# A change to a kernel

A Trainium2 kernel in Tile. Each change is traced through the code before it is run; then its result is given, and at the end why.

## The inputs

From the reference program:

~~~python
D_MODEL = 1024
BATCH = 1
SEQ = 256
DEPTH = 2
ATT_HEADS = 8
ATT_HEAD_DIM = 64
ATT_WIDTH = ATT_HEADS * ATT_HEAD_DIM
IDX_HEADS = 4
IDX_DIM = 64
TOPK_MAX = 256
Q_BLOCK = 128
M_HEADS = 4
M_HEAD_DIM = 128
M_WIDTH = M_HEADS * M_HEAD_DIM
CHUNK = 128
CONV_K = 4
D_FF = 2816
ROPE_THETA = 10000.0
EPS = 1e-6
IN_SIZES = (ATT_WIDTH, ATT_HEAD_DIM, ATT_HEAD_DIM, IDX_HEADS * IDX_DIM, IDX_DIM, IDX_HEADS, 2 * M_WIDTH, M_WIDTH, M_WIDTH, M_HEADS, M_HEADS)
IN_COLS = ATT_WIDTH + 2 * ATT_HEAD_DIM + IDX_HEADS * IDX_DIM + IDX_DIM + IDX_HEADS + 4 * M_WIDTH + 2 * M_HEADS
HEAD_DIM = 64
BLOCK_Q = 128
NEG_INF = -1e30
NORM_EPS = 1e-6
DA_HEADS = 4
DA_QK = DA_HEADS * 2 * HEAD_DIM
DA_V = DA_HEADS * 2 * HEAD_DIM
GRID_W = 64
NA_HEADS = 4
NA_WIDTH = NA_HEADS * HEAD_DIM
NA_WIN_ROWS = 8
NA_WIN_COLS = 16
DIL_CONFIGS = ((128, 1), (512, 4), (2048, 16))
DIL_GROUPS = 3
DIL_HEADS = 4
DIL_WIDTH = DIL_GROUPS * DIL_HEADS * HEAD_DIM
DIL_OUT = DIL_HEADS * HEAD_DIM
def setup_inputs(seed=0):
    out = dict(first_inputs(seed))
    for name, value in second_inputs(seed + 1).items():
        if name != "x":
            out[name + "_2"] = value
    return out
def setup_inputs(seed=0):
    import zlib
    import numpy as np
    out = dict(_drawn_inputs(seed))
    spreads = {}
    factors = {'conv_b': 3.434,
     'q_norm': 4.907,
     'k_norm': 5.29,
     'm_norm': 2.984,
     'ffn2_norm': 2.941,
     'mix_norm_g_2': 8.0,
     'ffn_norm_g_2': 4.126,
     'da_lambda_2': 5.318,
     'da_subln_g_2': 8.0,
     'na_rpb_2': 8.0,
     'router_group_b_2': 8.0,
     'router_expert_b_2': 6.783,
     'final_norm_g_2': 2.836}
    for name, (base, spread) in spreads.items():
        noise = np.random.default_rng([zlib.crc32(name.encode()), seed]).standard_normal(out[name].shape)
        drawn = base * np.exp(spread * noise) if base else spread * noise
        out[name] = jnp.asarray(drawn.astype(out[name].dtype))
    for name, factor in factors.items():
        out[name] = (out[name] * factor).astype(out[name].dtype)
    return out
~~~

## The kernel

This version passes the check below. Parts that the changes do not touch are left out, as marked.

~~~python
import math
from contextlib import ExitStack
import numpy as np
import concourse.bass as bass
import concourse.tile as tile
from concourse import mybir
F32 = mybir.dt.float32
F32R = mybir.dt.float32r
BF16 = mybir.dt.bfloat16
AF = mybir.ActivationFunctionType
ALU = mybir.AluOpType
S = 256
D = 1024
KT = 8
DFF = 2816
EPS = 1e-6
RING = 5
SPL = 4
BIG = 7
LA = 2
ADA_STEPS = KT + 4
CO = {}
CW = [0, 0, 0]
for _n, _w, _i in (("ident", 128, 0), ("cos2", 128, 1), ("sin2", 128, 1), ("cmask", 256, 1), ("cm_kq", 128, 1),
# ... lines 25 to 27 left out
    CW[_i] += _w
def token_order():
    return np.arange(S).reshape(S // 4, 4).T.reshape(-1)
def constants():
    out = [np.zeros((128, w), np.float32) for w in CW]
    def put(n, a):
        i, o, w = CO[n]
        out[i][:a.shape[0], o:o + w] = a
# ... lines 36 to 53 left out
    cos, sin = np.tile(np.cos(ang[order]).T, (4, 1)), np.tile(np.sin(ang[order]).T, (4, 1))
# ... lines 55 to 65 left out
    put("iota", np.tile(np.arange(64, dtype=np.float32), (128, 2)))
    put("sel4", np.repeat(np.eye(4, dtype=np.float32), 128, axis=1))
    return out
def ap(t, off, dims):
    return bass.AP(tensor=t.tensor, offset=t.offset + off, ap=[list(d) for d in dims])
class Ctx:
    pass
def setup(es, tc, aps):
# ... lines 74 to 77 left out
    c.const = es.enter_context(tc.tile_pool(name="const", bufs=1))
    c.ring = es.enter_context(tc.tile_pool(name="ring", bufs=RING))
    c.spl = es.enter_context(tc.tile_pool(name="spl", bufs=SPL))
    c.xh = c.const.tile([128, KT, S], F32R, name="xh")
    c.xl = c.const.tile([128, KT, S], F32R, name="xl")
    ps = es.enter_context(tc.tile_pool(name="ps", bufs=1, space=bass.MemoryType.PSUM, reuse_waits="tile"))
    c.bank = lambda tag="wk": ps.tile([128, 512], F32, name=tag, bufs=4 if tag == "acc" else 2)
    turn = iter(())
    def either():
        nonlocal turn
        t = next(turn, None)
        if t is None:
            turn = iter(("ax",))
            t = "wk"
        return c.bank(t)
    c.either = either
    load_consts(c, 0, c.const)
    c.ones = c.const.tile([128, 1], F32, name="ones")
    nc.vector.memset(c.ones, 1.0)
    c.nhalf = c.const.tile([128, 32], F32, name="nhalf")
    nc.gpsimd.memset(c.nhalf, -0.5)
    return c
def load_consts(c, i, pool):
    t = pool.tile([128, CW[i]], F32, name=f"cst{i}")
# ... lines 102 to 105 left out
    elif i == 1:
# ... lines 107 to 111 left out
        c.zero4 = pool.tile([4, 128], F32, name="zero4")
        c.nc.gpsimd.memset(c.zero4, 0.0)
    else:
        c.cosf = cv("cosf")
        c.sinf = cv("sinf").rearrange("p (a s) -> p a s", a=2)
        c.dmask = cv("dmask").rearrange("p (t s) -> p t s", t=2)
        c.below16 = pool.tile([128, 128], BF16, name="below16")
        c.nc.vector.tensor_copy(c.below16, cv("below"))
        c.ones16 = pool.tile([128, 1], BF16, name="ones16")
        c.nc.vector.memset(c.ones16, 1.0)
        c.iota = cv("iota")
def mm(c, out, lhsT, rhs, start, stop):
    c.nc.tensor.matmul(out, lhsT, rhs, start=start, stop=stop, skip_group_check=True)
class WStream:
    def __init__(self, c, items):
        self.c, self.items = c, items
        self.ready, self.loaded, self.pos = [], [], 0
        self.then, self.end = None, len(items)
        self.more, self.turn, self.ahead = None, 0, LA
    def load(self, n=1):
        c = self.c
        while n and self.pos < self.end:
            srcs, a, b, step = self.items[self.pos]
            self.pos += 1
            n -= 1
            raw = c.ring.tile([128, 2048], F32, name="raw")
            for src, r0, r1, c0, c1 in srcs:
                c.nc.sync.dma_start(raw[:, :a * b].rearrange("p (a b) -> p a b", a=a)[:, r0:r1, c0:c1], src)
            self.loaded.append((raw, a, b, step))
            if self.then:
                self.then()
    def fill(self, n):
        nc = self.c.nc
        while len([r for r in self.ready if type(r) is tuple]) < n and (self.loaded or self.pos < self.end):
            if not self.loaded:
                self.load()
            raw, a, b, step = self.loaded.pop(0)
            if not step:
                self.ready.append(raw)
                continue
            for r in range(0, a, step):
                o, e = r * b, step * b
                self.turn ^= 1
                pool = self.more if self.more and self.turn else self.c.spl
                pair = pool.tile([128, 2048], F32R, name="pair")
                hi, lo = pair[:, 0:1024], pair[:, 1024:2048]
                nc.scalar.copy(hi[:, :e], raw[:, o:o + e])
                nc.vector.tensor_sub(lo[:, :e], raw[:, o:o + e], hi[:, :e])
                self.ready.append((hi, lo))
    def deeper(self, pool, ahead):
        self.more, self.ahead = pool, ahead
    def get(self):
        self.fill(self.ahead + 1)
        return self.ready.pop(next(i for i, r in enumerate(self.ready) if type(r) is tuple))
    def get_raw(self):
        n = self.ahead + 1
        while all(type(r) is tuple for r in self.ready):
            self.fill(n)
            n += 1
        return self.ready.pop(next(i for i, r in enumerate(self.ready) if type(r) is not tuple))
class Side:
    def __init__(self):
        self.tasks = []
    def add(self, g):
        self.tasks.append(g)
        return g
    def tick(self, n=1):
        for _ in range(n):
            for g in list(self.tasks):
                try:
                    next(g)
                except StopIteration:
                    self.tasks.remove(g)
    def drain(self, g=None):
        while self.tasks if g is None else g in self.tasks:
            self.tick()
def pipe(units, width=2):
    units, active, free = list(units), [], True
# ... lines 190 to 202 left out
def sum_squares(c, eng, ssum, sqs):
    nc = c.nc
    for b in range(4):
        sq = ssum if b == 0 else sqs[b % len(sqs)]
        nc.scalar.square(sq, c.x[:, 2 * b:2 * b + 2])
        if b:
            eng.tensor_add(ssum, ssum, sq)
        yield
class Scaled:
    def __init__(self, c, g):
        self.c, self.g, self.wait = c, g, []
    def done(self, k):
        c = self.c
        c.nc.scalar.activation(c.xh[:, k], c.x[:, k], AF.Copy, scale=self.g[:, k:k + 1])
        self.wait.append(k)
        self.low(2)
    def low(self, left):
        c = self.c
        while len(self.wait) > left:
            k = self.wait.pop(0)
            c.nc.vector.scalar_tensor_tensor(c.xl[:, k], c.x[:, k], self.g[:, k:k + 1], c.xh[:, k], op0=ALU.mult, op1=ALU.subtract)
    def pe(self):
        pass
    def end(self):
        self.low(0)
def norm_steps(c, pool, ssum):
# ... lines 229 to 233 left out
    rc = pool.tile([128, 2], F32, name="rc", bufs=1)
# ... lines 235 to 240 left out
    r = pool.tile([128, S], F32, name="rstd", bufs=1)
    nc.scalar.copy(r, p[:, :S])
    yield rc, r
def ffn_items(wg, wu, wd, extra=()):
    np_ = DFF // 256
    gu = lambda w, p: ([(w[:, p * 256:(p + 1) * 256].rearrange("(k p) c -> p k c", p=128), 0, 8, 0, 256)], 8, 256, 4)
    dn = lambda p: ([(wd[p * 256:(p + 1) * 256, :].rearrange("(k p) c -> p k c", p=128), 0, 2, 0, 1024)], 2, 1024, 1)
    out = []
    for p in range(np_):
        out += [gu(wg, p)] + ([dn(p - 2)] if p > 1 else []) + [gu(wu, p)]
    out += [dn(np_ - 2), dn(np_ - 1)]
    when = ada_ticks()
    for r in reversed(range(len(extra))):
        out.insert(when[(r // 4) * ADA_STEPS + 2 * (r % 4)] // 2 + 1, extra[r])
    return out
def ada_ticks():
    a, b, n = 11, 6 * (DFF // 256) - 4, 3 * ADA_STEPS
    return [a + (b - a) * i // n for i in range(n)]
def ffn(c, ws, pre, extra, xo=None):
    nc, tc = c.nc, c.tc
    NP = DFF // 256
    with ExitStack() as es:
        pool = es.enter_context(tc.tile_pool(name="ffn", bufs=2, reuse_waits="tile"))
        c.ada_tmp = (pool.tile([128, 1024], F32, name="adapart", bufs=1), pool.tile([64, 512], F32, name="adarow", bufs=1))
        ssum = pool.tile([128, 2, S], F32, name="ssum", bufs=1)
        squares = sum_squares(c, nc.gpsimd, ssum, [pool.tile([128, 2, S], F32, name="sq") for _ in range(2)])
        hs = {}
        count, when = 0, ada_ticks()
        def tick():
            nonlocal count
            next(squares, None)
            if count == 2:
                next(squares, None)
            for _ in range(when.count(count)):
                next(extra, None)
            count += 1
# ... lines 277 to 294 left out
        def gate(p):
            gt = pool.tile([128, 512], F32, name="gt")
            nc.vector.tensor_mul(v(gt), v(g_.pop(p)), rstd[:, None, :].to_broadcast([128, 2, S]))
            nc.scalar.activation(gt, gt, AF.Silu)
            return gt
        def up(p, gt):
            ut = pool.tile([128, 512], F32, name="ut", bufs=1)
            nc.vector.tensor_mul(v(ut), v(u_.pop(p)), rstd[:, None, :].to_broadcast([128, 2, S]))
            nc.vector.tensor_mul(ut, ut, gt)
            hh = pool.tile([128, 512], F32R, name="hh", bufs=3)
            hl = pool.tile([128, 512], F32R, name="hl", bufs=3)
            nc.scalar.copy(hh, ut)
            nc.vector.tensor_sub(hl, ut, hh)
            hs[p] = (hh, hl)
        def down(p):
            hh, hl = hs.pop(p)
            for f in range(2):
                hi, lo = ws.get()
                sl = slice(f * 256, f * 256 + 256)
                for m in range(8):
                    o = acc[m // 2][:, (m % 2) * 256:(m % 2) * 256 + 256]
                    w = slice(m * 128, m * 128 + 128)
                    mm(c, o, hi[:, w], hh[:, sl], p == 0 and f == 0 and m % 2 == 0, False)
                    mm(c, o, hi[:, w], hl[:, sl], False, False)
                    mm(c, o, lo[:, w], hh[:, sl], False, False)
                tick()
        def last():
            hh, hl = hs.pop(NP - 1)
            w2 = [ws.get() for _ in range(2)]
# ... lines 324 to 347 left out
        one = pool.tile([128, 1], F32, name="one", bufs=1)
        nc.scalar.activation(one, c.ones, AF.Silu)
        rstd = next(norm)[1]
# ... lines 351 to 362 left out
NEG = -3.0e38
GONE = -3.4028e38
FAR = -1.0e30
# ... lines 366 to 370 left out
    rows = lambda h: slice(h * 512, h * 512 + 512)
    rr = lambda s: s.rearrange("(k p) c -> p k c", p=128)
    def tok(c0):
        return [([(rr(w[rows(h), c0:c0 + 512]), 0, 4, 0, 512)], 4, 512, 2) for h in range(2)]
# ... lines 375 to 416 left out
def pe_t(c, out, in_):
    n = in_.shape[0]
    c.nc.tensor.transpose(out, in_, c.ident[:n, :n])
def swapped(t, dims_before, off=0):
    return bass.AP(tensor=t.tensor, offset=t.offset + off + 32,
                   ap=[list(t.ap[0])] + [list(d) for d in dims_before] + [[-32, 2], [1, 32]])
def mixer1(c, ws, pre, par):
# ... lines 424 to 427 left out
    with tc.tile_pool(name="mix1", bufs=1, reuse_waits="tile") as pool:
        T = lambda shape, name, bufs=1, dt=F32: pool.tile(shape, dt, name=name, bufs=bufs)
        def T4(shape, rest=None):
            t = pool.tile([128, 1024], F32, name="s4", bufs=3)
            n = int(np.prod(shape))
            return t[:, :n]
        P = lambda n: par[:, P1[n][0]:P1[n][0] + P1[n][1]]
# ... lines 435 to 444 left out
        rc, rstd = next(norm)
# ... lines 446 to 453 left out
        def index():
# ... lines 455 to 492 left out
            for t in range(2):
                n = 128 * (t + 1)
                R = T4((4, 256)).rearrange("p (h s) -> p h s", h=4)
# ... lines 496 to 522 left out
        def mgates(res):
            gi = T([128, 2, 8], "gi")
            nc.vector.tensor_add(gi, tb[:, :, 452:460], P("gate_b")[:, None, :].to_broadcast([128, 2, 8]))
            G = T([128, 10, S], "s10")[0:4]
# ... lines 527 to 595 left out
        hs = T([128, 2, 4], "hs")
# ... lines 597 to 624 left out
        def heads(j):
# ... lines 626 to 653 left out
            PT = []
# ... lines 655 to 669 left out
        def attention():
            yield from queries()
            while idx in side.tasks:
                yield
            yield from pipe(heads(j) for j in range(4))
        at = side.add(attention())
# ... lines 676 to 705 left out
        SC = 0.25 * 128 ** -0.5
        sT = []
        Z = T([128, 10, S], "s10").rearrange("p a s -> p (a s)")
        z4 = lambda i: Z[:, i * 512:i * 512 + 512].rearrange("p (h l) -> p h l", h=4)
        C = Z[:, 1536:1536 + 520].rearrange("p (h d) -> p h d", h=4)
# ... lines 711 to 823 left out
def ada_items(w, u):
    return [([(w[k * 256:k * 256 + 256, u * 1024:u * 1024 + 1024].rearrange("(k p) c -> p k c", p=128), 0, 2, 0, 1024)], 2, 1024, 0)
            for k in range(4)]
def silu_c(c, pool, cc):
    nc = c.nc
    cs = pool.tile([128, 8], F32, name="cs", bufs=1)
    nc.scalar.activation(cs, cc, AF.Tanh, scale=0.5)
    nc.vector.scalar_tensor_tensor(cs, cs, 1.0, cc, op0=ALU.add, op1=ALU.mult)
    nc.vector.tensor_scalar(cs, cs, 0.5, None, op0=ALU.mult)
    return cs
def ada(c, ws, cs, part, row, u, par, mod):
    nc = c.nc
    P = lambda n: par[:, P2[n][0]:P2[n][0] + P2[n][1]]
# ... lines 837 to 861 left out
    def halves(base):
        for a in range(2):
            for m in range(4):
                o.extend(range(base + m * 64 + a * 32, base + m * 64 + a * 32 + 32))
# ... lines 866 to 882 left out
def mixer2_items(w, pa_, pn, pd, wout):
# ... lines 884 to 888 left out
    G = 4608
    def proj(mp):
        cs = slice(mp * 256, mp * 256 + 256)
        return ([(rr(pa_[:, cs]), 0, 4, 0, 256), (rr(pn[:, cs]), 4, 6, 0, 256), (rr(pd[:, cs]), 6, 8, 0, 256)], 8, 256, 4)
# ... lines 893 to 900 left out
            out.append(dn(mp - 1))
    return out + [dn(3)]
class Sums:
    def __init__(self, c, pool, extra=None):
        self.c, self.extra = c, extra
        self.ss = pool.tile([128, 2, 3], F32, name="ss", bufs=1)
        self.rc = pool.tile([128, 2], F32, name="rc", bufs=1)
        self.ready, self.seen, self.pt = [], set(), None
    def done(self, k):
        self.ready.append(k)
    def pe(self):
        c, nc = self.c, self.c.nc
        if self.ready and not self.pt:
            self.pt = [c.bank(n) for n in ("ax", "ax", "wk", "wk")]
        for k in self.ready:
            for t in range(2):
                pe_t(c, self.pt[2 * t + k // 4][:, (k % 4) * 128:(k % 4) * 128 + 128], c.x[:, k, t * 128:t * 128 + 128])
            if self.extra:
                self.extra(k)
            self.seen.add(k)
            for i, (a, n) in enumerate(((0, 4), (4, 2), (6, 2))):
                if k in range(a, a + n) and self.seen >= set(range(a, a + n)):
                    junk = c.xl.rearrange("p k s -> p (k s)")
                    for t in range(2):
                        nc.scalar.activation(junk[:, 0:n * 128], self.pt[2 * t + a // 4][:, (a % 4) * 128:(a % 4 + n) * 128],
                                             AF.Square, accum_out=self.ss[:, t, i:i + 1])
        self.ready = []
    def end(self):
        self.pe()
    def rstd(self):
        nc, rc = self.c.nc, self.rc
        nc.vector.tensor_reduce(rc, self.ss, axis=mybir.AxisListType.X, op=ALU.add)
        nc.vector.tensor_scalar(rc, rc, 1.0 / D, EPS, op0=ALU.mult, op1=ALU.add)
        nc.gpsimd.tensor_tensor(rc, rc, self.c.nhalf[:, 0:2], op=ALU.pow)
        return rc
def token_row(c, rc):
    p = c.bank("acc")
    for t in range(2):
        mm(c, p[:, t * 128:t * 128 + 128], rc[:, t:t + 1].to_broadcast([128, 128]), c.ident, True, True)
    return p[:, 0:S]
def norm_mod(c, sums, tmp, G, shift):
    nc = c.nc
    rrow = token_row(c, sums.rstd())
    hs = {}
    for k in range(KT + 1):
        if k < KT:
            hs[k] = tmp()
            nc.vector.scalar_tensor_tensor(hs[k], c.x[:, k], G[:, k:k + 1], rrow, op0=ALU.mult, op1=ALU.mult)
            nc.scalar.activation(c.xh[:, k], hs[k], AF.Identity, bias=shift[:, k:k + 1])
        if k:
            nc.vector.scalar_tensor_tensor(c.xl[:, k - 1], hs.pop(k - 1), shift[:, k - 1:k], c.xh[:, k - 1],
                                           op0=ALU.add, op1=ALU.subtract)
def split(c, hi, lo, src):
    c.nc.scalar.copy(hi, src)
    c.nc.vector.tensor_sub(lo, src, hi)
def mixer2_gain(c, pool, l, par, mod):
    G = pool.tile([128, 8], F32, name=f"G{l}", bufs=1)
    c.nc.vector.scalar_tensor_tensor(G, mod[:, 8:16], 1.0, par[:, P2["mix_g"][0]:P2["mix_g"][0] + 8], op0=ALU.add, op1=ALU.mult)
    return G
def diff_consts(c, pool, par, lam_init):
    nc = c.nc
    T = lambda shape, name: pool.tile(shape, F32, name=name, bufs=1)
    P = lambda n: par[:, P2[n][0]:P2[n][0] + P2[n][1]]
# ... lines 964 to 974 left out
def mixer2(c, ws, sums, pre, par, mod, bias_ap, G, lam_init, after_att, prepare):
# ... lines 976 to 982 left out
    keep = es.enter_context(tc.tile_pool(name="m2k", bufs=1, reuse_waits="tile"))
    oh, ol = {}, {}
    for n, k in (("a", 4), ("n", 2), ("d", 2)):
        oh[n] = keep.tile([128, k, S], F32R, name="oh" + n)
        ol[n] = keep.tile([128, k, S], F32R, name="ol" + n)
    gts = {}
    def gate_items(mp):
        for b in range(3):
            g = gts[mp, b] = keep.tile([128, 512], F32, name="gate", bufs=6)
            proj_feat(c, ws, tick, lambda p: nc.scalar.activation(g, p, AF.Tanh, scale=0.5))
    with tc.tile_pool(name="m2a", bufs=1, reuse_waits="tile") as pool:
        T = lambda shape, name, bufs=1, dt=F32: pool.tile(shape, dt, name=name, bufs=bufs)
        norm_mod(c, sums, lambda: T([128, 512], "e", 6)[:, 0:S], G, mod[:, 0:8])
        lam, gs = diff_consts(c, pool, par, lam_init)
        def rot(name, scale):
            def done(p):
                p = p.rearrange("p (a s) -> p a s", a=2)
                r = T([128, 2, S], "rot", 10)
                u = T([128, 2, S], "nm", 3)
                ps = bass.AP(tensor=p.tensor, offset=p.offset + S, ap=[list(p.ap[0]), [-S, 2], [1, S]])
                nc.vector.scalar_tensor_tensor(r, p, scale, c.cosf[:, None, :].to_broadcast([128, 2, S]),
                                               op0=ALU.mult, op1=ALU.mult)
                nc.vector.scalar_tensor_tensor(u, ps, scale, c.sinf, op0=ALU.mult, op1=ALU.mult)
                nc.vector.tensor_add(r, r, u)
                have[name] = r
            proj_feat(c, ws, tick, done)
        def values(name):
            def done(ps):
                v = T([128, 2, 512], name[0:1] + "v", 1 if name == "av" else 2)
                nc.scalar.copy(v[:, 0], ps[0])
                nc.vector.tensor_copy(v[:, 1], ps[1])
                have[name] = v
            proj_tok(c, ws, 512, tick, done)
        def plain(name, scale):
            def done(p):
                r = T([128, 2, S], "rot", 10)
                nc.scalar.activation(r.rearrange("p a s -> p (a s)"), p, AF.Copy, scale=scale)
                have[name] = r
            proj_feat(c, ws, tick, done)
        have = {}
        def wait(*names):
            while not all(n in have for n in names):
                yield
        def diff(g):
            yield from wait(("q", g), ("k", g))
            yield
            q, k = have["q", g], have["k", g]
# ... lines 1030 to 1045 left out
            for m in range(4):
# ... lines 1047 to 1050 left out
                if m == 1:
                    yield
            yield from wait("av")
            yield "next"
            PT = []
# ... lines 1056 to 1098 left out
        def dilated(t):
            yield from wait(*[(n, g) for n in "qk" for g in range(2, 5)])
            lg = [pa() for _ in range(4)]
            ts = slice(t * 128, t * 128 + 128)
# ... lines 1103 to 1116 left out
            for h in range(4):
# ... lines 1118 to 1120 left out
                if h == 1:
                    yield
            yield from wait("v0", "v1")
            yield "next"
            nc.vector.reciprocal(sm, sm)
            PT = []
# ... lines 1127 to 1153 left out
        def neigh(j):
            yield from wait("qn", "kn")
            if not nab:
                for h in range(4):
# ... lines 1158 to 1183 left out
            PT = []
# ... lines 1185 to 1201 left out
        SQ = 0.125
        at = side.add(pipe([diff(0), diff(1), dilated(0), dilated(1), neigh(0), neigh(1)]))
# ... lines 1204 to 1218 left out
    def merge(mp):
# ... lines 1220 to 1237 left out
        mh = keep.tile([128, 512], F32R, name="mh", bufs=2)
        ml = keep.tile([128, 512], F32R, name="ml", bufs=2)
# ... lines 1240 to 1242 left out
    def down(mp, mh, ml):
        for f in range(2):
            hi, lo = ws.get()
            sl = slice(f * 256, f * 256 + 256)
            for m in range(8):
                o = acc[m // 2][:, (m % 2) * 256:(m % 2) * 256 + 256]
                w = slice(m * 128, m * 128 + 128)
                mm(c, o, hi[:, w], mh[:, sl], mp == 0 and f == 0 and m % 2 == 0, False)
                mm(c, o, hi[:, w], ml[:, sl], False, False)
                mm(c, o, lo[:, w], mh[:, sl], False, False)
    def last(mh, ml):
        w2 = [ws.get() for _ in range(2)]
        for b in range(4):
# ... lines 1256 to 1279 left out
def na_bias(rpb):
    H = rpb.shape[0]
    pos = np.arange(S)
    r, cl = pos // 64, pos % 64
    lo = np.clip(cl - 8, 0, 48)
    dr = r[None, :] - r[:, None] + 7
    dc = cl[None, :] - cl[:, None] + 15
    ok = (cl[None, :] >= lo[:, None]) & (cl[None, :] < lo[:, None] + 16)
    b = rpb[:, dr, np.where(ok, dc, 0)]
    b = np.where(ok[None], b, np.float32(-1.0e30)).astype(rpb.dtype)
    b = b[:, token_order()][:, :, token_order()]
    return np.ascontiguousarray(b.reshape(H, 2, 128, S).transpose(2, 0, 1, 3))
NE = 32
CAP = 64
I32 = mybir.dt.int32
U32 = mybir.dt.uint32
class ExpertSlots:
    def __init__(self, c, w1, w3, w2, big):
        self.c = c
        self.w = (w1, w3, w2)
        u, d = [[[(n, e, i) for i in range(m)] for e in range(NE)] for n, m in (("u", 4), ("d", 2))]
        seq = list(u[0])
        for e in range(1, NE - 1):
            seq += u[e] + d[e - 1]
        self.seq = seq + d[NE - 2] + u[NE - 1] + d[NE - 1]
        b = [big] * BIG
        turn = [c.ring] * RING + [c.spl] * SPL + b
        n, rest = divmod(len(self.seq) - BIG, len(turn))
        self.pools = b + turn * n + ([c.spl] * SPL + b)[:rest]
        self.slots = len(turn)
        self.tiles, self.pos, self.used = {}, 0, 0
    def fetch(self, kind, e, i, t):
        nc = self.c.nc
        w1, w3, w2 = self.w
        if kind == "u":
            v = t.rearrange("p (k a c) -> p k a c", k=2, a=2)
            for a, w in enumerate((w1, w3)):
                nc.sync.dma_start(v[:, :, a], w[e, i * 256:i * 256 + 256].rearrange("(k p) c -> p k c", p=128))
        else:
            nc.sync.dma_start(t.rearrange("p (k c) -> p k c", k=2),
                              w2[e, i * 256:i * 256 + 256].rearrange("(k p) c -> p k c", p=128))
    def pump(self, limit=None):
        n = self.used + (self.slots if limit is None else limit)
        while self.pos < min(n, len(self.seq)):
            pool = self.pools[self.pos]
            t = pool.tile([128, 2048], F32R, name="pair").bitcast(F32) if pool is self.c.spl else pool.tile([128, 2048], F32, name="raw")
            self.fetch(*self.seq[self.pos], t)
            self.tiles[self.seq[self.pos]] = t
            self.pos += 1
    def one(self):
        self.pump(min(self.pos + 1, BIG))
    def get(self, kind, e, i):
        t = self.tiles.pop((kind, e, i))
        return t
    def done(self, n=1):
        self.used += n
        self.pump()
def expert_up(c, p, x, slots, others=iter(())):
    for k in range(KT):
        if k and k % 2 == 0:
            next(others, None)
        v = slots(k // 2).rearrange("p (k a c) -> p k a c", k=2, a=2)
        for h in range(2):
            mm(c, p[64 * h:64 * h + 64, :].rearrange("p (a c) -> p a c", a=2), x[:, k],
               v[:, k % 2, :, 256 * h:256 * h + 256], k == 0, k == KT - 1)
def expert_act(c, pool, p):
    s = pool.tile([128, 256], F32, name="sg", bufs=2)
    c.nc.scalar.activation(s, p[:, 0:256], AF.Silu)
    h = pool.tile([128, 256], F32, name="hm", bufs=2)
    c.nc.vector.tensor_mul(h, s, p[:, 256:512])
    return h
def expert_t(c, pool, h):
    p = c.either()
    for b in range(2):
        pe_t(c, p[:, b * 128:b * 128 + 128], h[:, b * 128:b * 128 + 128])
    t = pool.tile([128, 2, 128], F32, name="ht", bufs=2)
    c.nc.scalar.copy(t, p[:, 0:256].rearrange("p (b s) -> p b s", b=2))
    return t
def expert_down(c, pool, ht, slots):
    p = c.either()
    for r in range(4):
        v = slots(r // 2).rearrange("p (k c) -> p k c", k=2)
        for f in range(2):
            mm(c, p[64 * f:64 * f + 64, :], ht[:, r % 2, 64 * (r // 2):64 * (r // 2) + 64],
               v[:, r % 2, 512 * f:512 * f + 512], r == 0, r == 3)
    y = pool.tile([128, 512], F32, name="y", bufs=3)
    c.nc.vector.tensor_copy(y, p)
    return y
def scatter(c, acc, y, st, first, last):
    for f in range(4):
        for h in range(2):
            k = 4 * h + f
            r = slice(64 * h, 64 * h + 64)
            mm(c, acc[k // 2][:, (k % 2) * 256:(k % 2) * 256 + 256], y[r, f * 128:f * 128 + 128], st[r, :],
               first and f % 2 == 0, last)
def weighted(c, pool, posf, wf):
    p = c.either()
    for t in range(2):
        w = pool.tile([128, 128], F32, name="gw", bufs=2)
        c.nc.vector.tensor_scalar(w, c.iota, posf(t), wf(t), op0=ALU.is_equal, op1=ALU.mult)
        pe_t(c, p[:, t * 128:t * 128 + 128], w)
    st = pool.tile([128, S], F32, name="st", bufs=3)
    c.nc.scalar.copy(st, p[:, 0:S])
    return st
def affine(c, on_act, out, in_, scale, shift):
    if on_act:
        c.nc.scalar.activation(out, in_, AF.Identity, scale=scale, bias=shift)
    else:
        c.nc.vector.tensor_scalar(out, in_, scale, shift, op0=ALU.mult, op1=ALU.add)
def router_weights(c, pool, par, mod, wr, rcol, G):
    nc = c.nc
    P = lambda n: par[:, P2[n][0]:P2[n][0] + P2[n][1]]
    nc.vector.scalar_tensor_tensor(G, mod[:, 32:40], 1.0, P("ffn_g"), op0=ALU.add, op1=ALU.mult)
    p = c.either()
    for k in range(KT):
        mm(c, p[:, 0:36], mod[:, 24 + k:25 + k].to_broadcast([128, 128]), wr[:, k], k == 0, k == KT - 1)
    nc.vector.tensor_add(rcol, p[:, 0:36], P("rb"))
    nc.vector.tensor_mul(wr, wr, G[:, :, None].to_broadcast([128, KT, 36]))
class Routed(Sums):
    def __init__(self, c, pool, wr):
        super().__init__(c, pool, self.route)
        self.wr, self.logits, self.n = wr, None, 0
    def route(self, k):
        c = self.c
        if self.logits is None:
            self.logits = c.bank("acc")
        for t in range(2):
            mm(c, self.logits[:, t * 36:t * 36 + 36], c.x[:, k, t * 128:t * 128 + 128], self.wr[:, k],
               self.n == 0 and t == 0, self.n == KT - 1)
        self.n += 1
def moe(c, pool, es_, sums, pre, mod, rcol, G, more, ahead, over):
    nc, tc = c.nc, c.tc
    pw = c.either
    T = lambda shape, name, bufs=1, dt=F32: pool.tile(shape, dt, name=name, bufs=bufs)
    X = mybir.AxisListType.X
    V = nc.vector
# ... lines 1416 to 1418 left out
    rc, pt, pl = sums.rstd(), sums.pt, sums.logits
    L = T([128, 2, 36], "L")
# ... lines 1421 to 1425 left out
    def onehot(v, n, name):
        m = T([128, 2], name + "m")
        V.tensor_reduce(m, v, axis=X, op=ALU.max)
        mb = m[:, :, None].to_broadcast([128, 2, n])
        e = T([128, 2, n], name + "e")
        V.tensor_tensor(e, v, mb, op=ALU.is_equal)
        V.scalar_tensor_tensor(e, e, -64.0, c.iota[:, None, 0:n].to_broadcast([128, 2, n]), op0=ALU.mult, op1=ALU.add)
        f = T([128, 2], name + "f")
        V.tensor_reduce(f, e, axis=X, op=ALU.min)
        V.tensor_tensor(e, e, f[:, :, None].to_broadcast([128, 2, n]), op=ALU.is_equal)
        return e, m
# ... lines 1437 to 1461 left out
    def lows(b):
        for t in range(2):
            o = slice(b * 512, b * 512 + 512)
            V.scalar_tensor_tensor(hl[:, t, o], pt[2 * t + b], rc[:, t:t + 1], hh[:, t, o], op0=ALU.mult, op1=ALU.subtract)
# ... lines 1466 to 1469 left out
    def onehots(g):
        r = []
        for t in range(2):
            o = T([128, 4, CAP], "Gt", 4, F32R)
            V.tensor_tensor(o, c.iota[:, None, 0:CAP].to_broadcast([128, 4, CAP]),
                            pos[:, t, 4 * g:4 * g + 4, None].to_broadcast([128, 4, CAP]), op=ALU.is_equal)
            r.append(o)
        return r
    def gather(gt, n, xe):
        per = 512 // n
        for b in range(KT // per):
            p = pw()
            for j in range(per):
                k = b * per + j
                o = p[:, j * n:(j + 1) * n]
                for t in range(2):
                    g = gt[t].rearrange("p e s -> p (e s)") if n == 256 else gt[t]
                    mm(c, o, hh[:, t, k * 128:k * 128 + 128], g, j == 0 and t == 0, False)
                    mm(c, o, hl[:, t, k * 128:k * 128 + 128], g, False, t == 1)
            for j in range(per):
                k = b * per + j
                affine(c, j % 2, xe[:, k], p[:, j * n:(j + 1) * n], G[:, k:k + 1], shift[:, k:k + 1])
            yield
# ... lines 1493 to 1507 left out
    V.tensor_mul(w2, d, w1)
    wm = T([128, 2, 32], "wm")
    V.tensor_mul(f32(oh[0]), f32(oh[0]), w1[:, :, None].to_broadcast([128, 2, 32]))
    V.tensor_mul(f32(oh[1]), f32(oh[1]), w2[:, :, None].to_broadcast([128, 2, 32]))
    V.tensor_add(wm, f32(oh[0]), f32(oh[1]))
    acc = [c.bank("acc") for _ in range(4)]
    xe = {0: T([128, KT, 256], "xe", 2)}
    first = gather(gt, 256, xe[0])
    next(first)
    next(first)
    nxt = iter(())
    hms, sts, ys = {}, {}, {}
    def finish(e):
        ht = expert_t(c, pool, hms.pop(e))
        if e - 1 in ys:
            yield from spread(e - 1)
        dt_ = [es_.get("d", e, i) for i in range(2)]
        ys[e] = expert_down(c, pool, ht, lambda i: dt_[i])
        es_.done(2)
    def spread(e):
        scatter(c, acc, ys.pop(e), sts.pop(e), e == 0, e == NE - 1)
        yield
    every = lambda g: [None for _ in g]
    for e in range(NE):
        if e % 4 == 0 and e + 4 < NE:
            gt = onehots(e // 4 + 1)
            xe[e // 4 + 1] = T([128, KT, 256], "xe", 2)
            nxt = gather(gt, 256, xe[e // 4 + 1])
        if e == NE - 1:
            every(finish(e - 1))
            first = spread(e - 1)
        tiles = [es_.get("u", e, i) for i in range(4)]
        up = pw()
        expert_up(c, up, xe[e // 4][:, :, (e % 4) * CAP:(e % 4 + 1) * CAP], lambda i: tiles[i], first)
        es_.done(4)
        sts[e] = weighted(c, pool, lambda t: pos[:, t, e:e + 1], lambda t: wm[:, t, e:e + 1])
        hms[e] = expert_act(c, pool, up)
        next(nxt, None)
        if 0 < e < NE - 1:
            every(finish(e - 1))
    more()
    every(finish(NE - 1))
    ahead()
    every(spread(NE - 1))
    over(acc, mosti, pos, wm)
    for k in (0, 4, 1, 5, 2, 6, 3, 7):
        V.scalar_tensor_tensor(c.x[:, k], acc[k // 2][:, (k % 2) * 256:(k % 2) * 256 + 256], mod[:, 40 + k:41 + k],
                               c.x[:, k], op0=ALU.mult, op1=ALU.add)
        pre.done(k)
    pre.end()
def overflow(c, pool, big, w1, w3, w2, acc, mosti, pos, wm, mod, G):
    nc, tc = c.nc, c.tc
    hh = c.xh.rearrange("p k s -> p (k s)").rearrange("p (t d) -> p t d", t=2)
    hl = c.xl.rearrange("p k s -> p (k s)").rearrange("p (t d) -> p t d", t=2)
    n = nc.values_load(mosti[0:1, 0:1], min_val=0, max_val=S)
    with tc.If(n > CAP):
        with tc.For_i(0, NE, 1) as e:
            tiles = [big.tile([128, 2048], F32, name="raw") for _ in range(6)]
            for i in range(4):
                v = tiles[i].rearrange("p (k a c) -> p k a c", k=2, a=2)
                for a, w in enumerate((w1, w3)):
                    nc.sync.dma_start(v[:, :, a], w[bass.ds(e, 1), i * 256:i * 256 + 256].rearrange("o (k p) c -> p (o k) c", p=128))
            for i in range(2):
                nc.sync.dma_start(tiles[4 + i].rearrange("p (k c) -> p k c", k=2),
                                  w2[bass.ds(e, 1), i * 256:i * 256 + 256].rearrange("o (k p) c -> p (o k) c", p=128))
            for r in range(1, S // CAP):
                pr = pool.tile([128, 2], F32, name="pr", bufs=2)
                nc.vector.tensor_scalar(pr, pos[:, :, 0], -float(CAP * r), None, op0=ALU.add)
                p = c.either()
                gt = []
                for t in range(2):
                    g = pool.tile([128, 4, CAP], F32R, name="Gt", bufs=4)[:, 0]
                    nc.vector.tensor_scalar(g, c.iota[:, 0:CAP], pr[:, t:t + 1], None, op0=ALU.is_equal)
                    gt.append(g)
                for k in range(KT):
                    o = p[:, k * CAP:(k + 1) * CAP]
                    for t in range(2):
                        mm(c, o, hh[:, t, k * 128:k * 128 + 128], gt[t], k == 0 and t == 0, False)
                        mm(c, o, hl[:, t, k * 128:k * 128 + 128], gt[t], False, t == 1)
                xe = pool.tile([128, KT, 256], F32, name="xe", bufs=2)[:, :, 0:CAP]
                for k in range(KT):
                    affine(c, k % 2, xe[:, k], p[:, k * CAP:(k + 1) * CAP], G[:, k:k + 1], mod[:, 24 + k:25 + k])
                up = c.either()
                expert_up(c, up, xe, lambda i: tiles[i])
                ht = expert_t(c, pool, expert_act(c, pool, up))
                y = expert_down(c, pool, ht, lambda i: tiles[4 + i])
                st = weighted(c, pool, lambda t: pr[:, t:t + 1], lambda t: wm[:, t, 0:1])
                scatter(c, acc, y, st, False, True)
            for a in (pos, wm):
                tmp = pool.tile([128, 2, 32], F32, name="shift", bufs=2)
                nc.vector.tensor_copy(tmp[:, :, 0:31], a[:, :, 1:32])
                nc.vector.tensor_copy(a[:, :, 0:31], tmp[:, :, 0:31])
PG = dict(ffn1=0, mix=16, ffn2=32, final=48, c=56)
def program(tc, a):
    nc = tc.nc
    with ExitStack() as es:
        c = setup(es, tc, a)
        K = c.const
        fs = es.enter_context(ExitStack())
        pool = fs.enter_context(tc.tile_pool(name="first", bufs=1, side="right", reuse_waits="tile"))
        c.x = pool.tile([128, KT, S], F32, name="x0")
        g = K.tile([128, 64], F32, name="gains")
        nc.sync.dma_start(g, a["gains"])
        for b in range(4):
            nc.sync.dma_start(c.x[:, 2 * b:2 * b + 2], a["x"][:, 2 * b:2 * b + 2])
        gain = lambda n, l=0: g[:, PG[n] + 8 * l:PG[n] + 8 * l + 8]
        par2 = [K.tile([128, P2W], F32, name=f"par2_{l}") for l in range(2)]
        mod = [K.tile([128, 48], F32, name=f"mod{l}") for l in range(2)]
# ... lines 1616 to 1623 left out
        for l in range(2):
            items += mixer2_items(a["w_in_2"][l], a["w_proj_a_2"][l], a["w_proj_n_2"][l], a["w_proj_d_2"][l], a["w_out_2"][l])
            ends.append(len(items))
        ws = WStream(c, items)
        ws.end = ends[0]
        par1 = [pool.tile([128, P1W], F32, name="par1", bufs=1)]
# ... lines 1630 to 1634 left out
        def ada_steps(j):
            for l in range(2 if j == 3 else 0):
                m2c.append(mixer2_gain(c, second, l, par2[l], mod[l]))
            for l, u in units[3 * j:3 * j + 3]:
                yield from ada(c, ws, cs, *c.ada_tmp, u, par2[l], mod[l])
        pre = Scaled(c, gain("ffn1"))
# ... lines 1641 to 1643 left out
        for l in range(2):
            if l:
                par1 = [pool.tile([128, P1W], F32, name="par1", bufs=1)]
            nc.gpsimd.dma_start(par1[0], a["par1"][l])
            ffn(c, ws, Scaled(c, gain("mix", l)), ada_steps(2 * l))
            mixer1(c, ws, Scaled(c, gain("ffn2", l)), par1[0])
            pre, xo = Scaled(c, gain("ffn1", 1)), None
            if l:
                second = es.enter_context(tc.tile_pool(name="second", bufs=1, reuse_waits="tile"))
                xo = second.tile([128, KT, S], F32, name="x2")
                load_consts(c, 2, second)
                wr = second.tile([128, 2, KT, 36], F32, name="wr")
                nc.gpsimd.dma_start(wr, a["w_router"])
                rg = [second.tile([128, KT], F32, name=f"rg{i}") for i in range(2)]
                rcol = [second.tile([128, 36], F32, name=f"rcol{i}") for i in range(2)]
                pre = Sums(c, second)
            ffn(c, ws, pre, ada_steps(2 * l + 1), xo)
        fs.close()
        for l in range(2):
            w1, w3, w2 = (a[n][l] for n in ("expert_w1_2", "expert_w3_2", "expert_w2_2"))
            with ExitStack() as le:
                st = {}
                def open_slots():
                    big = le.enter_context(tc.tile_pool(name="big", bufs=BIG, side="right", reuse_waits="tile"))
                    st["big"] = big
                    st["ex"] = ExpertSlots(c, w1, w3, w2, big)
                    ws.then = st["ex"].one
                routed = Routed(c, second, wr[:, l])
                mixer2(c, ws, pre, routed, par2[l], mod[l], a["na_bias"][l], m2c[l], 0.8 - 0.6 * math.exp(-0.3 * l), open_slots,
                       lambda: router_weights(c, second, par2[l], mod[l], wr[:, l], rcol[l], rg[l]))
                ws.then = None
                st["ex"].pump()
                with tc.tile_pool(name="moe", bufs=1, reuse_waits="tile") as pool:
                    def more():
                        ws.end = ends[-1]
                        ws.load(RING)
                    pre = Sums(c, second)
                    moe(c, pool, st["ex"], routed, pre, mod[l], rcol[l], rg[l], more, lambda: ws.fill(LA + 1),
                        lambda *r: overflow(c, pool, st["big"], w1, w3, w2, *r, mod[l], rg[l]))
        with tc.tile_pool(name="last", bufs=2, reuse_waits="tile") as pool:
            rrow = token_row(c, pre.rstd())
            for b in range(4):
                y = pool.tile([128, 2, S], F32, name="yo")
                for i in range(2):
                    k = 2 * b + i
                    nc.vector.scalar_tensor_tensor(y[:, i], c.x[:, k], gain("final")[:, k:k + 1], rrow, op0=ALU.mult, op1=ALU.mult)
                nc.sync.dma_start(a["out"][:, 2 * b:2 * b + 2], y)
def lay_out(v):
    c_ = np.ascontiguousarray
    rows = lambda t: np.broadcast_to(t.reshape(1, -1), (128, t.size))
    cols = lambda t: t.reshape(-1, 128).T
    halves = lambda t: np.concatenate([t[32:], t[:32]])
    o = {}
    o["x"] = c_(v["x"][0].T.reshape(KT, 128, S).transpose(1, 0, 2))
    o["gains"] = c_(np.concatenate([cols(v["ffn1_norm"]), cols(v["mix_norm"]), cols(v["ffn2_norm"]),
                                    cols(v["final_norm_g_2"]), cols(v["c_2"])], 1))
    o["par1"] = c_(np.stack([np.concatenate([
        rows(v["gate_b"][l]), rows(v["q_norm"][l]), rows(halves(v["q_norm"][l])), rows(v["k_norm"][l]),
        rows(halves(v["k_norm"][l])), rows(v["m_norm"][l]),
        v["conv_w"][l][:, 0, :].reshape(4, 8, 128).transpose(2, 1, 0).reshape(128, 32), cols(v["conv_b"][l])], 1)
        for l in range(2)]))
    o["par2"] = c_(np.stack([np.concatenate([
        cols(v["mix_norm_g_2"][l]), cols(v["ffn_norm_g_2"][l]), cols(v["ada_b_2"][l]), rows(v["da_subln_g_2"][l]),
        rows(v["da_lambda_2"][l]), rows(v["router_group_b_2"][l]), rows(v["router_expert_b_2"][l]), cols(v["c_2"])], 1)
        for l in range(2)]))
    o["w_router"] = c_(np.concatenate([v["router_group_w_2"], v["router_expert_w_2"]], 2)
                       .reshape(2, KT, 128, 36).transpose(2, 0, 1, 3))
    o["w_if"] = c_(v["w_in"][:, :, 3012:3020].reshape(2, KT, 128, 8).transpose(0, 2, 1, 3))
    o["w_in_2"] = c_(v["w_in_2"][:, :, mixer2_order()])
    o["na_bias"] = np.stack([na_bias(v["na_rpb_2"][l]) for l in range(2)])
    o["ada_w"] = v["ada_w_2"]
    for n in ("ffn1_w_gate", "ffn1_w_up", "ffn1_w_down", "ffn2_w_gate", "ffn2_w_up", "ffn2_w_down", "w_in", "w_out",
              "w_proj_a_2", "w_proj_n_2", "w_proj_d_2", "w_out_2", "expert_w1_2", "expert_w3_2", "expert_w2_2"):
        o[n] = c_(v[n])
    for i, t in enumerate(constants()):
        o[f"cst{i}"] = t
    return o
def lay_back(out):
    y = np.empty((1, S, D), out.dtype)
    y[0, token_order()] = out.transpose(1, 0, 2).reshape(D, S).T
    return y
def kernel(**inputs):
    import concourse.bacc as bacc
    from concourse.bass_utils import run_bass_kernel_spmd
    arrays = lay_out({n: np.asarray(t) for n, t in inputs.items()})
    nc = bacc.Bacc("TRN2", target_bir_lowering=False, num_devices=1)
    a = {n: nc.dram_tensor(f"in_{n}", t.shape, mybir.dt.from_np(t.dtype), kind="ExternalInput").ap()
         for n, t in arrays.items()}
    a["out"] = nc.dram_tensor("out", (128, KT, S), F32, kind="ExternalOutput").ap()
    with tile.TileContext(nc) as tc:
        program(tc, a)
    r = run_bass_kernel_spmd(nc, [{f"in_{n}": t for n, t in arrays.items()}], core_ids=[0])
    out = r.results[0]["out"]
    return lay_back(out)
~~~

## The check

Each version is built for the chip and then run in the instruction-level simulator with its race detector on. The run must end, and the outputs must be finite and agree with the reference within bounds. A version can fail by a data race, a semaphore race, a deadlock, NaN or inf, wrong values, a read of memory that it has not written, or a refusal by the build. The simulator fills memory that was never written with NaN and refuses most reads of bytes that still belong to an earlier tile. Tile gives a tile its slot at its first write; tiles of one tag take their slots in the order in which the code first writes them, while other ready work may be reordered; a deadlock over slots is found when the kernel is built. The race detector takes semaphore waits and drains, with what follows from them, as order. Queue order serves between TensorE's matmuls and transposes, except in the row-tile case below; on another engine it does not order a compute instruction's write after an earlier compute instruction's read, whatever the distance. It also counts as data races, when nothing orders them, two engines on one PSUM bank and 32-partition quadrant, reads included; two matmuls from different row tiles of one tiling mode into one bank and quadrant; and two Pool instructions in which different Q7 cores both read or both write the same 16 partitions, the cores being counted from each operand's start partition. A wait on an engine's compute instruction covers its earlier compute instructions. Most reads of SBUF or PSUM bytes last written under another tensor's name are refused, padding included.

## Change 1, to the kernel above

~~~diff
--- before.py
+++ after.py
@@ -901,9 +901,9 @@
             out.append(dn(mp - 1))
     return out + [dn(3)]
 class Sums:
-    def __init__(self, c, pool, extra=None):
-        self.c, self.extra = c, extra
-        self.ss = pool.tile([128, 2, 3], F32, name="ss", bufs=1)
+    def __init__(self, c, pool, extra=None, groups=((0, 4), (4, 2), (6, 2))):
+        self.c, self.extra, self.groups = c, extra, groups
+        self.ss = pool.tile([128, 2, len(groups)], F32, name=f"ss{len(groups)}", bufs=1)
         self.rc = pool.tile([128, 2], F32, name="rc", bufs=1)
         self.ready, self.seen, self.pt = [], set(), None
     def done(self, k):
@@ -918,7 +918,7 @@
             if self.extra:
                 self.extra(k)
             self.seen.add(k)
-            for i, (a, n) in enumerate(((0, 4), (4, 2), (6, 2))):
+            for i, (a, n) in enumerate(self.groups):
                 if k in range(a, a + n) and self.seen >= set(range(a, a + n)):
                     junk = c.xl.rearrange("p k s -> p (k s)")
                     for t in range(2):
@@ -1355,14 +1355,15 @@
     t = pool.tile([128, 2, 128], F32, name="ht", bufs=2)
     c.nc.scalar.copy(t, p[:, 0:256].rearrange("p (b s) -> p b s", b=2))
     return t
-def expert_down(c, pool, ht, slots):
+def expert_down(c, pool, ht, slots, y=None):
     p = c.either()
     for r in range(4):
         v = slots(r // 2).rearrange("p (k c) -> p k c", k=2)
         for f in range(2):
             mm(c, p[64 * f:64 * f + 64, :], ht[:, r % 2, 64 * (r // 2):64 * (r // 2) + 64],
                v[:, r % 2, 512 * f:512 * f + 512], r == 0, r == 3)
-    y = pool.tile([128, 512], F32, name="y", bufs=3)
+    if y is None:
+        y = pool.tile([128, 512], F32, name="y", bufs=3)
     c.nc.vector.tensor_copy(y, p)
     return y
 def scatter(c, acc, y, st, first, last):
@@ -1372,13 +1373,14 @@
             r = slice(64 * h, 64 * h + 64)
             mm(c, acc[k // 2][:, (k % 2) * 256:(k % 2) * 256 + 256], y[r, f * 128:f * 128 + 128], st[r, :],
                first and f % 2 == 0, last)
-def weighted(c, pool, posf, wf):
+def weighted(c, pool, posf, wf, st=None):
     p = c.either()
     for t in range(2):
         w = pool.tile([128, 128], F32, name="gw", bufs=2)
         c.nc.vector.tensor_scalar(w, c.iota, posf(t), wf(t), op0=ALU.is_equal, op1=ALU.mult)
         pe_t(c, p[:, t * 128:t * 128 + 128], w)
-    st = pool.tile([128, S], F32, name="st", bufs=3)
+    if st is None:
+        st = pool.tile([128, S], F32, name="st", bufs=3)
     c.nc.scalar.copy(st, p[:, 0:S])
     return st
 def affine(c, on_act, out, in_, scale, shift):
@@ -1518,24 +1520,23 @@
     nxt = iter(())
     hms, sts, ys = {}, {}, {}
     def finish(e):
+        if e == NE - 1:
+            spread(e - 1)
         ht = expert_t(c, pool, hms.pop(e))
         if e - 1 in ys:
-            yield from spread(e - 1)
+            spread(e - 1)
         dt_ = [es_.get("d", e, i) for i in range(2)]
         ys[e] = expert_down(c, pool, ht, lambda i: dt_[i])
         es_.done(2)
     def spread(e):
         scatter(c, acc, ys.pop(e), sts.pop(e), e == 0, e == NE - 1)
-        yield
-    every = lambda g: [None for _ in g]
     for e in range(NE):
         if e % 4 == 0 and e + 4 < NE:
             gt = onehots(e // 4 + 1)
             xe[e // 4 + 1] = T([128, KT, 256], "xe", 2)
             nxt = gather(gt, 256, xe[e // 4 + 1])
         if e == NE - 1:
-            every(finish(e - 1))
-            first = spread(e - 1)
+            finish(e - 1)
         tiles = [es_.get("u", e, i) for i in range(4)]
         up = pw()
         expert_up(c, up, xe[e // 4][:, :, (e % 4) * CAP:(e % 4 + 1) * CAP], lambda i: tiles[i], first)
@@ -1544,12 +1545,12 @@
         hms[e] = expert_act(c, pool, up)
         next(nxt, None)
         if 0 < e < NE - 1:
-            every(finish(e - 1))
+            finish(e - 1)
     more()
-    every(finish(NE - 1))
+    finish(NE - 1)
     ahead()
-    every(spread(NE - 1))
     over(acc, mosti, pos, wm)
+    spread(NE - 1)
     for k in (0, 4, 1, 5, 2, 6, 3, 7):
         V.scalar_tensor_tensor(c.x[:, k], acc[k // 2][:, (k % 2) * 256:(k % 2) * 256 + 256], mod[:, 40 + k:41 + k],
                                c.x[:, k], op0=ALU.mult, op1=ALU.add)
@@ -1590,14 +1591,15 @@
                 up = c.either()
                 expert_up(c, up, xe, lambda i: tiles[i])
                 ht = expert_t(c, pool, expert_act(c, pool, up))
-                y = expert_down(c, pool, ht, lambda i: tiles[4 + i])
-                st = weighted(c, pool, lambda t: pr[:, t:t + 1], lambda t: wm[:, t, 0:1])
+                r2 = pool.tile([128, KT, 256], F32, name="xe", bufs=2).rearrange("p k s -> p (k s)")
+                y = expert_down(c, pool, ht, lambda i: tiles[4 + i], r2[:, 0:512])
+                st = weighted(c, pool, lambda t: pr[:, t:t + 1], lambda t: wm[:, t, 0:1], r2[:, 512:768])
                 scatter(c, acc, y, st, False, True)
             for a in (pos, wm):
                 tmp = pool.tile([128, 2, 32], F32, name="shift", bufs=2)
                 nc.vector.tensor_copy(tmp[:, :, 0:31], a[:, :, 1:32])
                 nc.vector.tensor_copy(a[:, :, 0:31], tmp[:, :, 0:31])
-PG = dict(ffn1=0, mix=16, ffn2=32, final=48, c=56)
+PG = dict(ffn1=0, mix=16, ffn2=32, c=48)
 def program(tc, a):
     nc = tc.nc
     with ExitStack() as es:
@@ -1606,7 +1608,7 @@
         fs = es.enter_context(ExitStack())
         pool = fs.enter_context(tc.tile_pool(name="first", bufs=1, side="right", reuse_waits="tile"))
         c.x = pool.tile([128, KT, S], F32, name="x0")
-        g = K.tile([128, 64], F32, name="gains")
+        g = K.tile([128, 56], F32, name="gains")
         nc.sync.dma_start(g, a["gains"])
         for b in range(4):
             nc.sync.dma_start(c.x[:, 2 * b:2 * b + 2], a["x"][:, 2 * b:2 * b + 2])
@@ -1673,21 +1675,24 @@
                        lambda: router_weights(c, second, par2[l], mod[l], wr[:, l], rcol[l], rg[l]))
                 ws.then = None
                 st["ex"].pump()
+                if l:
+                    final = c.dmask.rearrange("p t s -> p (t s)")
+                    nc.gpsimd.dma_start(final, a["final"])
                 with tc.tile_pool(name="moe", bufs=1, reuse_waits="tile") as pool:
                     def more():
                         ws.end = ends[-1]
                         ws.load(RING)
-                    pre = Sums(c, second)
+                    pre = Sums(c, second, groups=((0, 2), (4, 2), (2, 2), (6, 2)))
                     moe(c, pool, st["ex"], routed, pre, mod[l], rcol[l], rg[l], more, lambda: ws.fill(LA + 1),
                         lambda *r: overflow(c, pool, st["big"], w1, w3, w2, *r, mod[l], rg[l]))
-        with tc.tile_pool(name="last", bufs=2, reuse_waits="tile") as pool:
-            rrow = token_row(c, pre.rstd())
-            for b in range(4):
-                y = pool.tile([128, 2, S], F32, name="yo")
-                for i in range(2):
-                    k = 2 * b + i
-                    nc.vector.scalar_tensor_tensor(y[:, i], c.x[:, k], gain("final")[:, k:k + 1], rrow, op0=ALU.mult, op1=ALU.mult)
-                nc.sync.dma_start(a["out"][:, 2 * b:2 * b + 2], y)
+        rc = pre.rstd()
+        with tc.tile_pool(name="last", bufs=4, reuse_waits="tile") as pool:
+            for t in range(2):
+                for h in range(2):
+                    y = pool.tile([128, 512], F32, name="yo")
+                    hs = slice(h * 512, h * 512 + 512)
+                    nc.vector.scalar_tensor_tensor(y, pre.pt[2 * t + h], rc[:, t:t + 1], final[:, hs], op0=ALU.mult, op1=ALU.mult)
+                    nc.sync.dma_start(a["out"][t, :, hs], y)
 def lay_out(v):
     c_ = np.ascontiguousarray
     rows = lambda t: np.broadcast_to(t.reshape(1, -1), (128, t.size))
@@ -1696,7 +1701,8 @@
     o = {}
     o["x"] = c_(v["x"][0].T.reshape(KT, 128, S).transpose(1, 0, 2))
     o["gains"] = c_(np.concatenate([cols(v["ffn1_norm"]), cols(v["mix_norm"]), cols(v["ffn2_norm"]),
-                                    cols(v["final_norm_g_2"]), cols(v["c_2"])], 1))
+                                    cols(v["c_2"])], 1))
+    o["final"] = c_(rows(v["final_norm_g_2"]))
     o["par1"] = c_(np.stack([np.concatenate([
         rows(v["gate_b"][l]), rows(v["q_norm"][l]), rows(halves(v["q_norm"][l])), rows(v["k_norm"][l]),
         rows(halves(v["k_norm"][l])), rows(v["m_norm"][l]),
@@ -1720,7 +1726,7 @@
     return o
 def lay_back(out):
     y = np.empty((1, S, D), out.dtype)
-    y[0, token_order()] = out.transpose(1, 0, 2).reshape(D, S).T
+    y[0, token_order()] = out.reshape(S, D)
     return y
 def kernel(**inputs):
     import concourse.bacc as bacc
@@ -1729,7 +1735,7 @@
     nc = bacc.Bacc("TRN2", target_bir_lowering=False, num_devices=1)
     a = {n: nc.dram_tensor(f"in_{n}", t.shape, mybir.dt.from_np(t.dtype), kind="ExternalInput").ap()
          for n, t in arrays.items()}
-    a["out"] = nc.dram_tensor("out", (128, KT, S), F32, kind="ExternalOutput").ap()
+    a["out"] = nc.dram_tensor("out", (2, 128, D), F32, kind="ExternalOutput").ap()
     with tile.TileContext(nc) as tc:
         program(tc, a)
     r = run_bass_kernel_spmd(nc, [{f"in_{n}": t for n, t in arrays.items()}], core_ids=[0])
~~~

### Trace

1. The diff in order.
- `Sums.__init__`: takes `groups`; `ss` becomes [128,2,len(groups)] under tag `ss3` or `ss4`.
- `pe`: iterates `self.groups`.
- `expert_down`, `weighted`: accept a ready destination `y` or `st`.
- `moe`: `spread` and `finish` become plain functions; spread(30) moves into finish(31); `over` now precedes spread(31).
- `overflow`: `r2`, a second tile of tag `xe`, holds `y` and `st`.
- `PG`, `gains`: 64 to 56 columns, `c` at 48.
- `program`: `a["final"]` is loaded over `c.dmask`; `pre` gets four groups; the tail reads `pre.pt`; pool `last` has four slots.
- Host: `o["final"]`, `lay_back`, and the shape of `out`.

2. Do the four groups cover each feature once? `moe` calls `pre.done(k)` in order 0,4,1,5,2,6,3,7, then `pre.end()` runs `pe`. At k=1 group (0,2) is complete and slot 0 is written. At k=5, (4,2) writes slot 1; at k=3, (2,2) writes slot 2; at k=7, (6,2) writes slot 3. The read is `(a % 4) * 128:(a % 4 + n) * 128`: a=2 gives columns 256:512 of bank 2t, a=6 the same of bank 2t+1. All 2×4 entries of `ss4` are written before `tensor_reduce`, which leaves [128,2] in `rc`. Covered.

3. Square now reads columns 0:256 of bank 2t after k=1, while k=2 is still to be transposed into that bank. Can TensorE and ScalarE meet there? Both access the same PSUM tile, and Tile serializes two engines on one bank of a tensor even at disjoint columns. The junk stores into `c.xl` come after the overflow's `hl` reads in code order, and are tracked accesses of one tile. No conflict is left.

4. Tags in `second`. First writes of `ss3` run: the ffn's `pre`, Routed 0, Routed 1; `ss4`: moe 0, moe 1. Each older tile is consumed by its `rstd()` before the next of its tag is filled: the ffn's `pre` in `norm_mod`, Routed 0 at the start of moe 0, moe 0's `pre` in the next `norm_mod`. `rc` keeps its single slot and order. Space: one extra padded 32-byte item, while `gains` shrinks by 32 bytes.

5. The expert loop by hand. e=0: `first` still has two gather blocks, which `expert_up` consumes at k=2 and k=4, ahead of features 4..7. e=1: finish(0), with no `ys[-1]`. e=2: finish(1) transposes `hms[1]`, does spread(0) with start flags, then `expert_down`. A middle trip e=16: finish(15) does spread(14). e=31: finish(30) does spread(29) and makes ys[30]; `expert_up` then gets the exhausted `first`, and `next(others, None)` is harmless. After the loop, finish(31) calls spread(30) first, so the later `e - 1 in ys` is false; ys[31] is made. Then spread(31). Each of 0..31 is scattered exactly once, with no KeyError.

6. Does `over` before spread(31) alter the sums? The overflow's scatter has first=False and so adds onto `acc`, whose bits spread(0) set over every column. spread(31) also has first=False and adds. The Trainium skill's PSUM page states that `last_mm` has no observable effect on hardware, so on the chip stop=True in the overflow does not close anything. The overflow shifts `pos` and `wm`, but sts[31] was already computed by `weighted` inside the loop. h=0 uses rows 0..63 into acc[0..1], h=1 rows 64..127 into acc[2..3], in both places, so no bank takes two row tiles from scatter. The sum is the same apart from rounding order.

7. ys[31] and sts[31] stay live through the conditional block. Could the loop inside want their slots? It passes `r2[:, 0:512]` and `r2[:, 512:768]`, so tags `y` and `st` are not allocated there. Tag `xe` has 2 slots. r=1: xe takes A, r2 takes B. r=2: xe takes A, whose reader `expert_up` has finished in program order; r2 needs B, free after scatter of r=1, which TensorE reaches before. r=3 repeats. All earlier gather tiles are last read by `expert_up` for e=31 or an earlier e, before `over`. No cycle in slots follows.

8. Are r2's bytes written before reading? DVE copies [128,512], ScalarE copies [128,256]; scatter reads 0:512 and 512:768 by halves of 64 partitions. All of it was written under r2. Fully defined.

9. `final`: is dmask 1024 wide? Its width sits in left-out lines of the constants. The printed view is `p (t s)` with t=2, matched to one 512-column bank per head in `dilated(t)`, consistent with 2×512; a mismatch is not shown. The merge `p t s -> p (t s)` undoes the earlier split. The DMA is emitted after mixer2 of l=1, the last attention; Tile orders this write after the recorded dmask reads, and the tail's reads after the DMA. `c.iota` occupies other columns of that tile, so moe keeps its values.

10. The tail. `pe_t(c, self.pt[2 * t + k // 4][:, (k % 4) * 128...` puts token p of half t in the partition and feature 512h+j in column j of pt[2t+h]. The DVE instruction takes one PSUM input, `rc[:, t:t + 1]` per token, and `final[:, hs]` from SBUF: legal, as the PSUM page allows one PSUM tensor input. Do the pt banks survive? They are two `ax` and two `wk`; after `pre.end()` nothing allocates a bank, since `token_row` is gone. `rc` depends on every Square, so ScalarE is done with the banks.

11. Output: four [128,512] tiles take four slots, 8 KiB, in space moe has released. `out[t,:,hs]` writes disjoint blocks; `out.reshape(S, D)` gives row t*128+p, the position that `token_order()` maps. `rows(v["final_norm_g_2"])` is [128,1024], in feature order. `gains` holds 16+16+16+8=56 columns, with `c` at 48. `gain("final")` has no printed use left.

12. Weighing: no step reached a fault. The riskiest new access is the tail's read of `pre.pt`, closed by the absence of any later `c.bank` call and by the rc chain over all Squares. Next is the DMA over dmask, whose exact width remains unseen. The forecast is a pass.

Verdict before the run: it passes the check (chance of passing: 86 in 100).

### Result

The version passed the check.

## Why change 1 passed

A near version deadlocked:

~~~text
DeadlockException: Deadlock detected!
Tile y_16966 (needed by I-16854, BassTileConditionalBlock from kernel.py::1562) is waiting for a slot of tag 'y' (without tag= or offset=, a tile's tag is its name) of pool 'moe' (bufs=3); only 1 of that tag's slots is held (by y_16826), but this control-flow block can't start until as many are free as its body uses.
If the tiles on a line above must be live at the same time, raise bufs= for their tag or give some of them another tag.
  line 1736, in kernel: with tile.TileContext(nc) as tc:
~~~

From that version to this one:

~~~diff
--- before.py
+++ after.py
@@ -1356,5 +1356,5 @@
     c.nc.scalar.copy(t, p[:, 0:256].rearrange("p (b s) -> p b s", b=2))
     return t
-def expert_down(c, pool, ht, slots):
+def expert_down(c, pool, ht, slots, y=None):
     p = c.either()
     for r in range(4):
@@ -1363,5 +1363,6 @@
             mm(c, p[64 * f:64 * f + 64, :], ht[:, r % 2, 64 * (r // 2):64 * (r // 2) + 64],
                v[:, r % 2, 512 * f:512 * f + 512], r == 0, r == 3)
-    y = pool.tile([128, 512], F32, name="y", bufs=3)
+    if y is None:
+        y = pool.tile([128, 512], F32, name="y", bufs=3)
     c.nc.vector.tensor_copy(y, p)
     return y
@@ -1373,5 +1374,5 @@
             mm(c, acc[k // 2][:, (k % 2) * 256:(k % 2) * 256 + 256], y[r, f * 128:f * 128 + 128], st[r, :],
                first and f % 2 == 0, last)
-def weighted(c, pool, posf, wf):
+def weighted(c, pool, posf, wf, st=None):
     p = c.either()
     for t in range(2):
@@ -1379,5 +1380,6 @@
         c.nc.vector.tensor_scalar(w, c.iota, posf(t), wf(t), op0=ALU.is_equal, op1=ALU.mult)
         pe_t(c, p[:, t * 128:t * 128 + 128], w)
-    st = pool.tile([128, S], F32, name="st", bufs=3)
+    if st is None:
+        st = pool.tile([128, S], F32, name="st", bufs=3)
     c.nc.scalar.copy(st, p[:, 0:S])
     return st
@@ -1590,6 +1592,7 @@
                 expert_up(c, up, xe, lambda i: tiles[i])
                 ht = expert_t(c, pool, expert_act(c, pool, up))
-                y = expert_down(c, pool, ht, lambda i: tiles[4 + i])
-                st = weighted(c, pool, lambda t: pr[:, t:t + 1], lambda t: wm[:, t, 0:1])
+                r2 = pool.tile([128, KT, 256], F32, name="xe", bufs=2).rearrange("p k s -> p (k s)")
+                y = expert_down(c, pool, ht, lambda i: tiles[4 + i], r2[:, 0:512])
+                st = weighted(c, pool, lambda t: pr[:, t:t + 1], lambda t: wm[:, t, 0:1], r2[:, 512:768])
                 scatter(c, acc, y, st, False, True)
             for a in (pos, wm):
~~~

The easiest place to break was slot supply at the conditional block. `over(acc, mosti, pos, wm)` now runs before `spread(NE - 1)`, so `ys[31]` and `sts[31]` are still live when `tc.If(n > CAP)` must start.

The message gives the deciding rule: a control-flow block "can't start until as many are free as its body uses". In the near version the body called `expert_down` once for each r in `range(1, S // CAP)`, that is r = 1, 2, 3: three `y` tiles against `bufs=3`. One slot was held, by `y_16826`, likely `ys[31]`, so two were free. Its reader, the last scatter, came after the block: a deadlock found at build time. Tag `st` has the same count, three tiles on three slots with `sts[31]` held; the message does not name it.

The lines that keep this version right are `r2 = pool.tile([128, KT, 256], F32, name="xe", bufs=2)...` and the `r2[:, 0:512]` and `r2[:, 512:768]` passed on: the body takes no `y` or `st` slot. It takes both `xe` slots, and both are free there, since `xe[6]` is last read at e=27 and `xe[7]` at e=31. In the original kernel, `every(spread(NE - 1))` stood before `over`, so no `y` or `st` was live.

On a chip. No chip run of this version is shown, and a pass in the simulator leaves that open.

The trace in hindsight. The forecast was right. Step 7 decided it: it asked whether the live `ys[31]` and `sts[31]` meet the block's slots, saw that `y` and `st` are no longer allocated there, and found the gather tiles all read before `over`. It did not state the rule that the block needs its whole slot count free at its start, which the message supplies. Step 9 rested on left-out widths of `dmask`; the run settles that doubt for the simulator. Step 12 ranked the tail's `pre.pt` read as riskiest, though the near version broke at the block.

To carry over. When a tile's last reader is moved past a `tc.If` block, count for each tag the slots the block's body uses and the slots still held at its start by tiles that the body does not use; together they must fit in `bufs`.
